# Two-layer modulated network with state-space, pooling and gated feed-forward blocks

A Trainium2 kernel in Tile, and a series of changes to it. Each change is traced through the code, then its result is given.

The kernel runs a state-space stage and then, in `main`, a GLU, a gated feed-forward block, a pooling block and a second feed-forward block. Weight pieces stream by DMA into three `st` buffers, and the scalar and vector engines split each into F16 high and low parts in a ring of four slots (the low part of the first piece lies in `G`), which the tensor engine multiplies three ways into PSUM. Each branch result is scaled into `ym` by `sums`, which also collects squares in `acc`. `norms` turns them into reciprocal roots with `rsqrt2`, and `chain` adds the normalised branch to `x` and forms the next block's input. The code runs under a manual schedule, with data dependences and slot releases tracked per tile; generators in `fins` delay the evacuation of most matmul groups.

## The inputs

The reference program's inputs, by name, type and shape:

~~~text
x: float32 [1, 256, 2048]
c: float32 [1, 2048]
ctx: float32 [1, 256, 2048]
c_ctx: float32 [2048]
ada_w: float32 [2, 2048, 12288]
ada_b: float32 [2, 12288]
norm_g: float32 [2, 4, 2048]
s5_lam_re: float32 [1, 2, 128, 64]
s5_lam_im: float32 [1, 2, 128, 64]
s5_log_step: float32 [1, 2, 128]
s5_b_re: float32 [1, 2, 128, 64, 16]
s5_b_im: float32 [1, 2, 128, 64, 16]
s5_c_re: float32 [1, 2, 128, 16, 64]
s5_c_im: float32 [1, 2, 128, 16, 64]
s5_d: float32 [1, 2048]
s5_glu_w: float32 [1, 2048, 4096]
pool_w: float32 [1, 4, 512, 512]
pool_scale: float32 [1, 2048]
ffn_up: float32 [2, 2048, 11264]
ffn_conv: float32 [2, 3, 11264]
ffn_conv_b: float32 [2, 11264]
ffn_down: float32 [2, 5632, 2048]
~~~

## The kernel

This version passes the check below. Parts that the changes do not touch are left out, as marked.

~~~python
import concourse.bass as bass
from concourse import mybir
F16 = mybir.dt.float16
F32 = mybir.dt.float32
I32 = mybir.dt.int32
AF = mybir.ActivationFunctionType
OP = mybir.AluOpType
PSUM = bass.MemoryType.PSUM
DRAM = bass.MemoryType.DRAM
P = 128
NT = 16
SEQ = 256
NG = 128
HG = 64
NFF = 44
WS = 128.0
EPS = 1e-6
MAGIC = 12582912.0
C_ID, C_BO, C_ON, C_MK, C_SEL, C_E = 0, 128, 256, 384, 400, 408
C_N = C_E + 1024
Q_AB, Q_NG, Q_CB, Q_PS, Q_D, Q_C = 0, 192, 320, 496, 512, 528
Q_N = Q_C + 32
ORDER = """
# ... lines 24 to 36 left out
class Net:
    def __init__(self, tc, A):
        self.tc, self.nc, self.A = tc, tc.nc, A
    def tt(self, out, a, b, op):
        self.nc.vector.tensor_tensor(out=out, in0=a, in1=b, op=op)
    def mul(self, out, a, b):
        self.tt(out, a, b, OP.mult)
    def add(self, out, a, b):
        self.tt(out, a, b, OP.add)
    def sub(self, out, a, b):
        self.tt(out, a, b, OP.subtract)
    def ts(self, out, a, s1, op0, s2=None, op1=None):
        if op1 is None:
            self.nc.vector.tensor_scalar(out, a, s1, None, op0)
        else:
            self.nc.vector.tensor_scalar(out, a, s1, s2, op0, op1)
    def stt(self, out, a, s, b, op0, op1):
        self.nc.vector.scalar_tensor_tensor(out, a, s, b, op0, op1)
    def act(self, out, a, f, scale=1.0, bias=0.0):
        if isinstance(bias, float) and bias == 0.0:
            self.nc.scalar.activation(out, a, f, scale=scale)
        else:
            self.nc.scalar.activation(out, a, f, bias=bias, scale=scale)
    def copy(self, out, a, scale=1.0):
        self.act(out, a, AF.Copy, scale)
    def mm(self, out, l, r, start, stop):
        self.nc.tensor.matmul(out, l, r, start=start, stop=stop)
    def rsqrt(self, y, a, t):
        yi = y.bitcast(I32)
        ti = t.bitcast(I32)
        self.ts(ti, a.bitcast(I32), 1, OP.logical_shift_right)
        self.ts(yi, ti, -1.0, OP.mult, 1597463007.0, OP.add)
        for _ in range(3):
            self.stt(t, y, -0.5, y, OP.mult, OP.mult)
            self.mul(t, t, a)
            self.stt(y, t, 1.5, y, OP.add, OP.mult)
# ... lines 73 to 170 left out
    PART = (
# ... lines 172 to 176 left out
    def units(self):
        for i, (m, c0, n) in enumerate(self.PART[:8]):
            kn = 2048 // n
            for k in range(0, NT, kn):
                yield i, k, kn
    def feed(self, n=1):
        for _ in range(n):
            if self.todo:
                self.feed1()
    def feed1(self):
# ... lines 187 to 196 left out
        if k0 == 0:
            self.gv = self.mst.tile([P, nq], F32, tag="sm", name=f"gv{part}")
        for k in range(kn):
            for q in range(4):
                self.mm(
                    self.gv[32 * q : 32 * q + 32, :],
                    self.cpad[:, k0 + k, :],
                    w[:, k, q * nq : (q + 1) * nq],
                    k0 + k == 0,
                    k0 + k == NT - 1,
                )
        if k0 + kn == NT:
            self.full = part
    def finish(self):
        if self.full is None:
            return
        i = self.full
        self.full = None
        m, c0, n = self.PART[i]
        nq = n // 4
        nb = nq // 128
        rows = self.small.tile([P, nq], F32, tag="rows", name=f"rows{i}")
        self.copy(rows, self.gv)
        pc = self.mst.tile([P, nb, 8], F32, tag="bc", name=f"gc{i}")
        for b in range(nb):
            self.mm(pc[:, b, :], rows[:, b * 128 : (b + 1) * 128], self.con[:, C_SEL : C_SEL + 8], True, True)
        j0, nj = c0 // 128, n // 128
        ab = self.par[:, Q_AB + m * 16 + j0 : Q_AB + m * 16 + j0 + nj].rearrange("p (q b) -> p q b", q=4)
        pv = self.small.tile([P, 2, 4, nb], F32, tag="pcs", name=f"pcs{i}")
        self.copy(pv, pc.rearrange("p b (r q) -> p r q b", r=2))
        self.nc.gpsimd.tensor_tensor(
            out=self.mod[:, m, :, j0 : j0 + nj].rearrange("p r (q b) -> p r q b", q=4),
            in0=pv,
            in1=ab[:, None].to_broadcast([P, 2, 4, nb]),
            op=OP.add,
        )
    def stream(self):
        A, half = self.A, lambda a: [a[:, :2048], a[:, 2048:]]
        self.pieces = []
        for i in range(NT):
            self.pieces += half(A["glu"][i])
        for l in range(2):
            a, b = half(A["up"][l, 0]), half(A["up"][l, 1])
            self.pieces += [a[0], b[0], a[1], b[1]]
            for i in range(2, NFF):
                self.pieces += half(A["up"][l, i])
            for j in range(NT):
                d = A["down"][l, j]
                self.pieces += [d[:, 0:2048], d[:, 2048:4096], d[:, 4096:5632]]
        self.piece = self.loaded = self.highs = self.lows = 0
        self.ring = [[t[:, i * 1024 : (i + 1) * 1024].bitcast(F16) for t in (self.WH, self.WL)] for i in range(4)]
        self.low0 = self.G[:, 10240:11264].bitcast(F16)
    def load(self):
        q = self.loaded
        if q < len(self.pieces):
            self.loaded += 1
            self.nc.sync.dma_start(self.st[q % 3][:, : self.pieces[q].shape[-1]], self.pieces[q])
    def parts(self, q):
        n = self.pieces[q].shape[-1]
        hi, lo = self.ring[q % 4]
        return self.st[q % 3][:, :n], hi[:, :n], (lo if q else self.low0)[:, :n]
    def high(self, p):
        while self.highs <= p and self.highs < len(self.pieces):
            w, hi, lo = self.parts(self.highs)
            self.highs += 1
            self.copy(hi, w, WS)
    def ensure(self, p):
        while self.lows <= p and self.lows < len(self.pieces):
            self.high(self.lows)
            w, hi, lo = self.parts(self.lows)
            self.lows += 1
            self.stt(lo, w, WS, hi, OP.mult, OP.subtract)
            self.load()
    def take(self):
        self.piece += 1
        return self.parts(self.piece - 1)[1:]
    def prods(self, ps, hi, lo, vh, vl, first, last):
        self.mm(ps, hi, vh, first, False)
        self.mm(ps, hi, vl, False, False)
        self.mm(ps, lo, vh, False, last)
    def half_pair(self, ps, k0):
        hi, lo = (t.rearrange("p (k v n) -> p k v n", k=8, v=2) for t in self.take())
        for v in range(2):
            for k in range(8):
                self.prods(ps[v], hi[:, k, v], lo[:, k, v], self.uh(k0 + k), self.ul(k0 + k), k0 + k == 0, k0 + k == NT - 1)
    def uh(self, k):
        return self.zh[k // 8][:, k % 8]
    def ul(self, k):
        return self.zl[k // 8][:, k % 8]
    def glu0(self):
        self.pg0 = [self.mst.tile([P, SEQ], F32, tag=tg, name=f"pg0_{tg}") for tg in ("sm", "bc")]
        self.half_pair(self.pg0, 0)
    def run(self):
# ... lines 290 to 294 left out
        with tc.tile_pool(name="const", bufs=1) as cp, tc.tile_pool(name="mst", bufs=1, space=PSUM) as self.mst, tc.manual_schedule():
            self.con = cp.tile([P, C_E], F32, name="con")
            self.par = cp.tile([P, Q_N], F32, name="par")
            self.cpad = cp.tile([P, NT, 32], F32, name="cpad")
            self.mod = cp.tile([P, 12, 2, NT], F32, name="mod")
            self.Z = cp.tile([P, 4096], F32, name="Z")
            self.st = [cp.tile([P, 2048], F32, name=f"st{i}") for i in range(4)]
            self.G = cp.tile([P, 12288], F32, name="G")
            self.XW = cp.tile([P, 8192], F32, name="XW")
            self.X, self.WL = self.XW[:, 0:4096], self.XW[:, 4096:8192]
            self.Y = cp.tile([P, 4160], F32, name="Y")
            self.WH = cp.tile([P, 4096], F32, name="WH")
# ... lines 307 to 312 left out
            sg = cp.tile([P, NT, 2], F32, name="sg")
# ... lines 314 to 321 left out
    def s5(self):
        tc, nc, A = self.tc, self.nc, self.A
        con, par = self.con, self.par
        with tc.tile_pool(name="s5c", bufs=1) as cp, tc.tile_pool(name="tb", bufs=2) as tb, tc.tile_pool(
            name="small", bufs=1
        ) as self.small, tc.tile_pool(name="s5y", bufs=1, space=PSUM) as pp, tc.tile_pool(name="s5tr", bufs=2, space=PSUM) as ptr:
# ... lines 328 to 330 left out
            Z = [self.Z[:, i * 2048 : (i + 1) * 2048] for i in range(2)]
            U = self.Y.rearrange("p (g k) -> p g k", k=64)
            Bb = self.WH[:, 0:3072].rearrange("p (v x) -> p v x", v=3)
            TA = self.WH[:, 3072:4032].rearrange("p (k v g) -> p k v g", k=5, v=3)
            QX = cp.tile([P, 3, 8, HG], F32, name="QX")
            QY = self.st[3][:, 0:1536].rearrange("p (v s g) -> p v s g", v=3, s=8)
            QO = cp.tile([P, 3, 8, HG], F32, name="QO")
            ab = cp.tile([P, 2, NG], F32, name="ab")
            fr = cp.tile([P, 3, NG], F32, name="fr")
            rst = cp.tile([P, 2, 32], F32, name="rst")
            ck = cp.tile([P, 4, HG], F32, name="ck")
            gsc = cp.tile([P, 4, 4], F32, name="gsc")
# ... lines 343 to 354 left out
            def pos_lo(x):
                v = x.rearrange("p g (r j) -> p (g r) j", j=8)
                self.add(v, v, pos[:, 0:256][:, :, None].to_broadcast([P, 256, 8]))
            def pos_hi(x, tab):
                v = x.rearrange("p g (r j) -> p g r j", j=8)
                self.add(v, v, tab.rearrange("p (g x) -> p g x", g=64)[:, :, None, :].to_broadcast([P, 64, 4, 8]))
            def stats(x, v):
                st = ptr.tile([P, 16, 32], F32, tag="tr", name=f"st{v}")
                for h in range(2):
                    sq = e[4 + h].rearrange("p (g k) -> p g k", k=32)
                    self.act(sq, x[:, h * 64 : (h + 1) * 64], AF.Square)
                    for k in range(4):
                        self.mm(st, con[:, C_BO : C_BO + 128], sq[:, k * 16 : (k + 1) * 16], h == 0 and k == 0, h == 1 and k == 3)
                return st
            def stats2(sts):
                a = self.small.tile([P, 2, 32], F32, name="ra")
                t = self.small.tile([P, 2, 32], F32, name="rt")
                for v in range(2):
                    nc.vector.tensor_reduce(a[:, v], sts[v].rearrange("p g k -> p k g"), mybir.AxisListType.X, OP.add)
                self.ts(a, a, EPS, OP.add)
                self.rsqrt(rst, a, t)
            def rbc(v):
                return rst[:, v][:, None, :].to_broadcast([P, 64, 32])
# ... lines 378 to 381 left out
            def disc1():
                yield from self.exp(dt, ls, w[:, 3], w[:, 4])
                self.mul(th, li, dt)
                self.mul(w[:, 7], lr, dt)
            def disc2():
                gens = [
                    self.sincos(ab[:, 1], ab[:, 0], th, w[:, 3], w[:, 4], w[:, 5], w[:, 6]),
                    self.exp(mg, w[:, 7], v3[:, 0], v3[:, 1]),
                ]
                while gens:
                    for g in list(gens):
                        if next(g, 0) == 0:
                            gens.remove(g)
                    yield 1
# ... lines 396 to 430 left out
            def powers(h, pw):
                t = tb.tile([P, 2, 4, HG], F32, tag="t", name=f"pt{h}")
# ... lines 433 to 449 left out
            def q_b(QB, pw):
                for lo, s in ((0, 7), (64, 0)):
                    nc.gpsimd.memset(QB[lo : lo + 64, 0, s], 0.0)
                    nc.gpsimd.memset(QB[lo : lo + 64, 1:3, s], 1.0)
                self.copy(QB[0:64, :, 0:7], pw[0:64, 1:4, 6::-1])
                self.copy(QB[64:128, :, 1:8], pw[64:128, 1:4, 0:7])
            def q_o(pw):
                self.copy(QO[0:64], pw[0:64, 1:4])
                self.copy(QO[64:128], pw[64:128, 1:4, ::-1])
            def q_a(pw):
                self.ts(TA[:, 0, 0:2], pw[:, 0:2, 7], 0.0, OP.add)
                t = self.small.tile([P, 2, HG], F32, name="qat", tag="sc1")
                for k in range(5):
                    if k < 4:
                        re, im = TA[:, k, 0], TA[:, k, 1]
                        self.mul(t[:, 0], re, re)
                        self.mul(t[:, 1], im, im)
                        self.stt(TA[:, k + 1, 1], re, 2.0, im, OP.mult, OP.mult)
                        self.sub(TA[:, k + 1, 0], t[:, 0], t[:, 1])
                    self.ts(TA[:, k, 2], TA[:, k, 1], -1.0, OP.mult)
            def gsc4(q, r, l):
                return q[:, r, :, l : l + 8].rearrange("p s g -> p g s")[:, :, :, None].to_broadcast([P, 8, 8, 16])
            def c_load(h, b):
                t = self.small.tile([P, 2, 8, 16], F32, name=f"cb{h}_{b}", tag="cb", bufs=3)
                nc.gpsimd.dma_start(t, A["c"][h * 8 + b])
                self.cb[h, b] = t
# ... lines 476 to 478 left out
            def b_ops(h, b, QB, Bk, Bt):
# ... lines 480 to 482 left out
                Cz = self.small.tile([P, 4, 2, 2, 32], F32, name=f"Cz{h}_{b}", tag="Cz", bufs=2)
# ... lines 484 to 499 left out
            def b_turn(h, b):
                bk, bt, Cz = self.bp.pop((h, b))
                for r in range(2):
                    ps = ptr.tile([P, 8, 128], F32, tag="tr", name=f"pb{h}_{b}_{r}")
# ... lines 504 to 507 left out
                lg = ptr.tile([P, 2, 512], F32, tag="tr", name=f"lg{h}_{b}")
# ... lines 509 to 520 left out
                L = lag[b]
                self.copy(L[:, 7:15].rearrange("p s c -> p (s c)"), lg[:, 1, 0:128])
                self.copy(L[:, 0:7].rearrange("p s c -> p (s c)"), lg[:, 0, 0:112])
                dm = self.small.tile([P, 2, 16], F32, name=f"dm{h}_{b}", tag="dm", bufs=2)
# ... lines 525 to 529 left out
            def s_unit(h, b, Bt):
                bt = Bt.rearrange("p (g r x) -> p g r x", g=8, r=2)
                ps = ptr.tile([P, 8, 2, 64], F32, tag="tr", name=f"pS{h}_{b}")
                for g in range(8):
                    u = U[:, b * 8 + g].rearrange("p (v k) -> p v k", v=2)
                    for r in range(2):
                        self.mm(ps[0:64, g, r], bt[:, g, r, 0:64], u, True, True)
                        self.mm(ps[64:128, g, r], bt[:, g, r, 64:128], u[:, :, ::-1], True, True)
                    if g == 3:
                        yield 1
                self.copy(St[:, 1:64, :, b * 8 : b * 8 + 8].rearrange("p k r g -> p g r k"), ps[:, :, :, 0:63])
            def tree(ga, gb):
                n, st = 16, 2
                ng = gb - ga
                for lev in range(5):
# ... lines 545 to 547 left out
                    A_ = TA[:, lev, 0, ga:gb][:, None, None, :].to_broadcast([P, n, 2, ng])
                    B_ = TA[:, lev, 1:3, ga:gb][:, None].to_broadcast([P, n, 2, ng])
                    t = [tb.tile([P, n, 2, ng], F32, tag="t", name=f"tr{self.nst}_{i}") for i in range(2)]
# ... lines 551 to 560 left out
            def scan():
                A_ = TA[:, 0, 0][:, None, :].to_broadcast([P, 2, HG])
                for k in range(31):
                    H = Sl[:, k]
                    t1 = self.small.tile([P, 2, HG], F32, name=f"sc1_{self.nst}", tag="sc1")
                    t2 = self.small.tile([P, 2, HG], F32, name=f"sc2_{self.nst}", tag="sc2")
# ... lines 567 to 572 left out
            def o_view(b):
                k = b % 3
                return self.G[:, k * 3072 : (k + 1) * 3072].rearrange("p (v g s c) -> p v g s c", v=3, g=8, s=8)
            Mm = [self.X[:, i * 1024 : (i + 1) * 1024] for i in range(4)] + [e[4][:, 1024:2048]]
            Hm = [QX.rearrange("p v s g -> p (v s g)")[:, i * 768 : (i + 1) * 768].rearrange("p (g v k) -> p g v k", g=8, v=3) for i in range(2)]
            def c_ops(h, b):
                cb = self.cb.pop((h, b))
                cd = self.small.tile([P, 8, 16], F32, name=f"cd{h}_{b}", tag="cd", bufs=2)
                O = o_view(b)
                l = b * 8
                def k(r):
                    c = cd if r == 0 else cb[:, r - 1]
                    self.mul(O[:, r], c[:, :, None, :].to_broadcast([P, 8, 8, 16]), gsc4(QO, r, l))
# ... lines 586 to 591 left out
            def m_turn(h, b):
                L = lag[b].rearrange("p s c -> p (s c)")
                ps = ptr.tile([P, 8, 128], F32, tag="tr", name=f"pm{h}_{b}")
                for t in range(8):
                    nc.tensor.transpose(ps[:, t], L[:, (7 - t) * 16 : (7 - t) * 16 + 128], self.ident)
                self.copy(Mm[b % 5].rearrange("p (g t c) -> p t g c", g=8, t=8), ps.rearrange("p t (g c) -> p t g c", g=8))
            def hist(b):
                Hs = Hm[b % 2]
                l = b * 8
                self.copy(Hs[0:64, :, 1:3], Sl[0:64, :, :, l : l + 8].rearrange("p k r g -> p g r k"))
                self.copy(Hs[64:128, :, 1:3], Sl[64:128, ::-1, :, l : l + 8].rearrange("p k r g -> p g r k"))
                nc.gpsimd.tensor_tensor(out=Hs[:, :, 0], in0=Hs[:, :, 1], in1=Hs[:, :, 2], op=OP.add)
            def y_unit(h, b):
                if b % 4 == 0:
                    self.yt[h, b // 4] = pp.tile([P, 1024], F32, tag="y", name=f"y{h}_{b}")
# ... lines 607 to 619 left out
            def y_out(J):
                z = tb.tile([P, 8, 8, 16], F32, tag="t", name=f"gz{J}")
                self.act(z, self.yt[J // 2, J % 2].rearrange("p (g s c) -> p s g c", g=8, s=8), AF.Gelu_apprx_tanh)
                yield 1
                ps = ptr.tile([P, 8, 4, 32], F32, tag="tr", name=f"pz{J}")
# ... lines 625 to 631 left out
            def columns(J, es):
                c = slice(4 * J, 4 * J + 4)
                for v in range(2):
                    self.stt(gsc[:, 2 * v], self.mod[:, 1, v, c], 1.0, par[:, Q_NG + 4 * J : Q_NG + 4 * J + 4], OP.add, OP.mult)
                    self.ts(gsc[:, 2 * v + 1], self.mod[:, 0, v, c], 0.0, OP.add)
                pk = ptr.tile([P, 8, 4, 4], F32, tag="tr", name=f"pk{J}")
                for g in range(8):
                    self.mm(pk[:, g], es[:, g], gsc, True, True)
                j = 32 * (J % 2)
                self.copy(ck[:, :, j : j + 32].rearrange("p v (g q) -> p v g q", g=8), pk.rearrange("p g v q -> p v g q"))
            def mod_of(h, g0, g1, v):
                t = slice(32 * (1 - v), 32 * (1 - v) + 32)
                out = U[:, g0:g1, t]
                return out, rx[:, g0:g1] if h and v == 0 else out
            def modulate(h, j, v):
                s = slice(32 * j, 32 * j + 32)
                out, src = mod_of(h, 32 * j, 32 * j + 32, v)
                c = lambda i: ck[:, 2 * v + i, s][:, :, None].to_broadcast([P, 32, 32])
                mid = src if h else out
                self.mul(mid, src, c(0))
                yield 1
                self.add(out, mid, c(1))
            def scaled(b0, b1):
                s = slice(b0 * 8, b1 * 8)
                self.mul(U[:, s, 32:64], xr[:, s], rst[:, 1][:, None, :].to_broadcast([P, (b1 - b0) * 8, 32]))
                yield 1
                self.mul(U[:, s, 0:32], cx[:, s], rst[:, 0][:, None, :].to_broadcast([P, (b1 - b0) * 8, 32]))
# ... lines 659 to 661 left out
            def inputs():
                self.mul(U[:, 0:HG, 0:32], rc, rbc(0))
                yield 1
                pos_hi(rx, tab)
                yield 1
                self.mul(rx, rx, rbc(1))
            def es_load():
                es[1] = tb.tile([P, 8, 128], F32, tag="t", name="es1")
                nc.gpsimd.dma_start(es[1], A["con"][:, C_E:].rearrange("p (g x) -> p g x", g=8))
            self.yt = {}
            pw = [pview(e[3]), pview(Z[1])]
            QB = [QX, QY]
# ... lines 674 to 676 left out
            def st(v):
                sts[v] = stats((cx, xr)[v], v)
# ... lines 679 to 731 left out
            steps = (s.split("*") for s in ORDER.split())
            for tok in (s[0] for s in steps for _ in range(int(s[1]) if len(s) > 1 else 1)):
                if tok in live:
                    if next(live[tok], 0) == 0:
# ... lines 736 to 738 left out
                if hasattr(r, "__next__"):
                    live[tok] = r
                    next(r)
            assert not any(next(r, 0) for r in live.values())
            self.feed(-self.unit % 16)
            self.finish()
    def main(self):
        tc, nc, A = self.tc, self.nc, self.A
        par, con = self.par, self.con
        with tc.tile_pool(name="m1", bufs=1) as mp, tc.tile_pool(name="tm", bufs=2) as tm, tc.tile_pool(
            name="mps", bufs=6, space=PSUM
        ) as mps:
            mst = self.mst
            x = self.X.rearrange("p (k t) -> p k t", t=SEQ)
            ym = self.Y[:, 0:4096].rearrange("p (k t) -> p k t", t=SEQ)
            ghi, glo = (self.G[:, i * 5632 : (i + 1) * 5632].bitcast(F16).rearrange("p (k t) -> p k t", t=SEQ) for i in range(2))
            acc = self.G[:, 11264:12288].rearrange("p (v t) -> p v t", v=4)
            gac = mp.tile([P, 1024], F32, name="gac")
            ring_a = [self.st[3], mp.tile([P, 2048], F32, name="ra")]
            vec = mp.tile([P, 3, NT], F32, name="vec")
            cvs = mp.tile([P, 2, 3, 88], F32, name="cvs")
            pcm = self.G[:, 11264 : 11264 + 8 * 4 + 8 * 64]
            load, high, ensure, take, prods, uh, ul = self.load, self.high, self.ensure, self.take, self.prods, self.uh, self.ul
            uf = self.Z.rearrange("p (k t) -> p k t", t=SEQ)
            cvf = cvs.rearrange("p l w t -> p (l w t)")
            nc.gpsimd.dma_start(pcm, A["pcm"])
            nc.gpsimd.dma_start(cvf, A["cv"])
            nc.gpsimd.dma_start(x, A["xcm"])
            def position():
                self.add(
# ... lines 769 to 776 left out
                )
                self.ts(cvf, cvf, 1.0 / WS, OP.mult)
            def gate(l, n, m, s):
                q = Q_NG + (l * 4 + n) * 16
                self.stt(vec[:, 0], self.mod[:, l * 6 + m, 0], s, par[:, q : q + 16], OP.mult, OP.mult)
            def scale(l, n, m):
                q = Q_NG + (l * 4 + n) * 16
                self.stt(vec[:, 1], self.mod[:, l * 6 + m, 0], 1.0, par[:, q : q + 16], OP.add, OP.mult)
            late = []
            self.hold = False
            pick = mp.tile([P, 2, 32], F32, name="pick")
            nc.gpsimd.memset(pick, 0.0)
            for r in range(2):
                nc.gpsimd.memset(pick[:, r, r : r + 1], 1.0)
            def gemv_out(m, q):
                yield 1
                self.hold = False
                if q == 0:
                    self.gr = mst.tile([P, 272], F32, tag="sm", name=f"gm{m}")
                gr = self.gr
                for j in range(4):
                    self.mm(gr[32 * j : 32 * j + 32, 0:256], pick[:, q], gac[:, j * 256 : j * 256 + 256], q == 0, q == 1)
                if q == 0:
                    return
                yield 1
                rows = tm.tile([P, 256], F32, tag="sg", name=f"gr{m}")
                self.copy(rows, gr[:, 0:256])
                yield 1
                for b in range(2):
# ... lines 806 to 814 left out
                def load(u):
                    if u < len(todo):
                        nc.sync.dma_start(ring_a[u % 2], A["ada"][base + u])
# ... lines 818 to 840 left out
            def gemv_late():
                if late and next(late[0], 0) == 0:
                    late.clear()
            def need(m):
                while self.have < m:
                    if late:
                        gemv_late()
                    else:
                        next(adv)
            def some():
                self.credit += self.rate
                gemv_late()
                while self.credit >= 1.0 and not self.hold:
                    self.credit -= 1.0
                    next(adv)
            fins = []
            def step():
                for g in list(fins):
                    if next(g, 0) == 0:
                        fins.remove(g)
            def after(more=True):
                some()
                if more:
                    ensure(self.piece + 3)
                step()
            def drain():
                while fins:
                    step()
            def pair(ps, fin, last=False):
                for k0 in (0, 8):
                    self.half_pair(ps, k0)
                    if k0:
                        fins.append(fin)
                    after(not (last and k0))
            msx = mp.tile([P, 2], F32, name="msx")
            def sums(n, i, ps, sq, s, lag=False):
                self.nq += 1
                q = acc if i == 0 else tm.tile([P, 4, SEQ], F32, tag="q", name=f"q{self.nq}", bufs=3)
                self.act(ym[:, i], ps, AF.Copy, s)
                self.act(q[:, 0], ps, AF.Square, sq)
                if n > 1:
                    self.act(q[:, 2], ym[:, i], AF.Square)
                if n == 4:
                    self.act(q[:, 3], x[:, i], AF.Square)
                yield 1
                if n > 1:
                    self.stt(q[:, 1], ym[:, i], 2.0, x[:, i], OP.mult, OP.mult)
                if i == NT - 1:
                    self.last_q = q
                elif i:
                    if lag:
                        yield 1
                    self.add(acc[:, 0:n], acc[:, 0:n], q[:, 0:n])
            self.nq = 0
            def rsqrt2(y, a, t):
                self.ts(t.bitcast(I32), a.bitcast(I32), 1, OP.logical_shift_right)
                self.ts(y.bitcast(I32), t.bitcast(I32), -1.0, OP.mult, 1597463007.0, OP.add)
                c = lambda v, i: v[:, i : i + 1]
                for k in (3.0, 12.0, 768.0):
                    for i in range(2):
                        self.ts(c(t, i), c(y, i), c(a, i), OP.mult, c(y, i), OP.mult)
                    for i in range(2):
                        self.stt(c(y, i), c(t, i), -k, c(y, i), OP.add, OP.mult)
            def norms(n):
                self.nq += 1
                def total(t, nm):
                    ps = mps.tile([P, 4, 2], F32, tag="mm", name=f"{nm}{self.nq}")
                    for v in range(n):
                        for hf in range(2):
                            self.mm(ps[:, v, hf : hf + 1], t[:, v, hf * 128 : hf * 128 + 128], self.ones[:, 0:1], True, True)
                    return ps[:, 0:n]
                sm = tm.tile([P, 4, 2], F32, tag="sa", name=f"sa{self.nq}")
                r = tm.tile([P, 2], F32, tag="r", name=f"r{self.nq}")
                w = tm.tile([P, 2, 2], F32, tag="rw", name=f"rw{self.nq}")
                t = tm.tile([P, 2, 2], F32, tag="rt", name=f"rt{self.nq}")
                bc = [pl.tile([P, SEQ], F32, tag=tg, name=f"{tg}{self.nq}bc") for pl, tg in ((mst, "bc"), (mps, "mm"))]
                dg = tm.tile([P, 2, 2, 128], F32, tag="hc", name=f"dg{self.nq}")
                for g in fins[:-1]:
                    for _ in g:
                        pass
                pa = total(acc, "pa")
                drain()
                self.ts(sm[:, 0:n], pa, 0.0, OP.add)
                self.ts(sm[:, 0], sm[:, 0], EPS, OP.add)
                if n == 4:
                    self.ts(sm[:, 3], sm[:, 3], EPS, OP.add)
                self.add(sm[:, 0:n], sm[:, 0:n], total(self.last_q, "pq"))
                if n == 4:
                    self.ts(msx, sm[:, 3], 0.0, OP.add)
                def spread(v):
                    for hf in range(2):
                        self.ts(dg[:, v, hf], self.ident, w[:, v, hf : hf + 1], OP.mult, -0.25, OP.mult)
                    for hf in range(2):
                        self.mm(bc[v][:, hf * 128 : hf * 128 + 128], self.ones, dg[:, v, hf], True, True)
                c = lambda v, i: v[:, i : i + 1]
                rsqrt2(w[:, 0], sm[:, 0], t[:, 0])
                spread(0)
                if n == 1:
                    return bc
                self.ts(r, w[:, 0], -1.0 / 8192.0, OP.mult)
                for i in range(2):
                    self.ts(c(t[:, 0], i), c(sm[:, 2], i), c(r, i), OP.mult, c(sm[:, 1], i), OP.add)
                for i in range(2):
                    self.ts(c(msx, i), c(t[:, 0], i), c(r, i), OP.mult, c(msx, i), OP.add)
                rsqrt2(w[:, 1], msx, t[:, 1])
                spread(1)
                return bc
            def chain(bc, sh, parted=True):
                parts = [(0, 1), (1, 2)] + [(i, i + 2) for i in range(2, NT, 2)]
                tl = {}
                def op_t(a, b):
                    self.mul(ym[:, a:b], ym[:, a:b], bc[0][:, None, :].to_broadcast([P, b - a, SEQ]))
                def op_x(a, b):
                    self.add(x[:, a:b], x[:, a:b], ym[:, a:b])
                def op_r(a, b):
                    t = uf[:, a:b]
                    if parted:
                        t = tl[a] = tm.tile([P, 2, SEQ], F32, tag="u", name=f"u{self.nq}_{a}", bufs=3)
                    self.mul(t[:, : b - a], x[:, a:b], bc[1][:, None, :].to_broadcast([P, b - a, SEQ]))
                    for i in range(a, b):
                        self.act(t[:, i - a], t[:, i - a], AF.Identity, vec[:, 1, i : i + 1], sh[:, i : i + 1])
                    if parted:
                        self.copy(self.zh[a // 8][:, a % 8 : a % 8 + b - a], t[:, : b - a])
                def op_lo(a, b):
                    if not parted:
                        return
                    s = slice(a % 8, a % 8 + b - a)
                    self.sub(self.zl[a // 8][:, s], tl.pop(a)[:, : b - a], self.zh[a // 8][:, s])
                op_t(*parts[0])
                for s, ab in enumerate(parts):
                    op_x(*ab)
                    if s + 1 < len(parts):
                        op_t(*parts[s + 1])
                    op_r(*ab)
                    if s:
                        op_lo(*parts[s - 1])
                        yield parts[s - 1][1]
                op_lo(*parts[-1])
                yield NT
            def glu_fin(i, ps):
                sg = tm.tile([P, SEQ], F32, tag="sg", name=f"sg{i}")
                self.act(sg, ps[1], AF.Sigmoid, 1.0 / WS)
                self.stt(sg, ps[0], 1.0 / WS, sg, OP.mult, OP.mult)
                yield 1
                yield from sums(4, i, sg, 1.0, vec[:, 0, i : i + 1])
            def glu_job(i):
                ps = [mps.tile([P, SEQ], F32, tag="mm", name=f"pg{i}_{v}") for v in range(2)]
                pair(ps, glu_fin(i, ps), i == NT - 1)
            def up_fin(l, i, pv):
                h = tm.tile([P, 2, SEQ], F32, tag="hc", name=f"hc{l}_{i}")
                c = lambda v: v * NFF + i
                cv = lambda k, v: cvs[:, l, k, c(v) : c(v) + 1]
                for v in range(2):
                    self.act(h[:, v], pv[v], AF.Identity, cv(1, v), par[:, Q_CB + l * 88 + c(v) : Q_CB + l * 88 + c(v) + 1])
                for v in range(2):
                    self.stt(h[:, v, 1:SEQ], pv[v][:, 0 : SEQ - 1], cv(0, v), h[:, v, 1:SEQ], OP.mult, OP.add)
                for v in range(2):
                    self.stt(h[:, v, 0 : SEQ - 1], pv[v][:, 1:SEQ], cv(2, v), h[:, v, 0 : SEQ - 1], OP.mult, OP.add)
                yield 1
                self.act(h[:, 1], h[:, 1], AF.Silu)
                self.mul(h[:, 0], h[:, 0], h[:, 1])
                yield 1
                self.copy(ghi[:, i], h[:, 0])
                self.sub(glo[:, i], h[:, 0], ghi[:, i])
            def up_first(l, bc, sh):
                p0 = self.piece
                self.piece += 4
                ensure(p0 + 1)
                pv = [mps.tile([P, SEQ], F32, tag="mm", name=f"pf{l}_{v}") for v in range(4)]
                k = 0
                for done in chain(bc, sh):
                    while k < done:
                        if k % 8 == 0:
                            ws = [[t.rearrange("p (k n) -> p k n", k=8) for t in self.parts(p0 + k // 4 + i)[1:]] for i in range(2)]
                        for i in range(2):
                            hi, lo = ws[i]
                            for v in range(2):
                                w = slice(v * 128, v * 128 + 128)
                                prods(pv[2 * i + v], hi[:, k % 8, w], lo[:, k % 8, w], uh(k), ul(k), k == 0, k == NT - 1)
                        k += 1
                        if k == 2:
                            ensure(p0 + 2)
                            high(p0 + 3)
                        if k == 6:
                            ensure(p0 + 3)
                ensure(p0 + 5)
                for i in range(2):
                    fins.append(up_fin(l, i, pv[2 * i : 2 * i + 2]))
                after()
            def up_job(l, i):
                ps = [mps.tile([P, SEQ], F32, tag="mm", name=f"pu{l}_{i}_{v}") for v in range(2)]
                pair(ps, up_fin(l, i, ps))
            def down_job(l, j):
                ps = mps.tile([P, SEQ], F32, tag="mm", name=f"pd{l}_{j}")
                for f0 in (0, 16, 32):
                    hi, lo = (t.rearrange("p (k n) -> p k n", n=128) for t in take())
                    for k in range(hi.shape[1]):
                        f = f0 + k
                        prods(ps, hi[:, k], lo[:, k], ghi[:, f], glo[:, f], f == 0, f == NFF - 1)
                    if f0 == 32:
                        if j == 0:
                            need(l * 6 + 5)
                            gate(l, 3, 5, 1.0 / WS)
                        fins.append(sums(3 - 2 * l, j, ps, 1.0 / WS, vec[:, 0, j : j + 1]))
                        if j == NT - 1:
                            break
                    after()
            def ffn(l, bc, rates):
                self.rate = rates[0]
                up_first(l, bc, self.mod[:, l * 6 + 3, 0])
                for i in range(2, NFF):
                    up_job(l, i)
                self.rate = rates[1]
                for j in range(NT):
                    if j == NT - 1:
                        self.rate = 0.0
                    down_job(l, j)
            mem = [self.G[:, i * 2048 : (i + 1) * 2048] for i in range(5)]
            band = mem[3].rearrange("p (h g t) -> p h g t", h=2, g=4)
            wp = [mem[i].rearrange("p (k n) -> p k n", k=4) for i in (0, 1, 2, 1)]
            vts = [mem[i][:, j : j + 1024].rearrange("p (h n) -> p h n", h=2) for i in (4, 0) for j in (0, 1024)]
            def pool_load():
                nc.sync.dma_start(mem[0], A["pool"][0])
                nc.sync.dma_start(mem[1], A["pool"][1])
                nc.sync.dma_start(mem[3], A["band"])
                nc.sync.dma_start(mem[2], A["pool"][2])
            def pooling(bc):
                need(8)
                self.mul(vec[:, 2], self.mod[:, 8, 0], par[:, Q_NG + 80 : Q_NG + 96])
                self.mul(vec[:, 2], vec[:, 2], par[:, Q_PS : Q_PS + 16])
                out = chain(bc, self.mod[:, 6, 0], False)
                done = 0
                def ahead(n):
                    nonlocal done
                    while done < min(n, NT):
                        done = next(out)
                def first(g):
                    ahead(4 * g + 4)
                    pv = [mps.tile([P, 512], F32, tag="mm", name=f"pp{g}_{h}") for h in range(2)]
                    for k in range(4):
                        for h in range(2):
                            self.mm(pv[h], uf[:, 4 * g + k, h * 128 : h * 128 + 128], wp[g][:, k], k == 0, k == 3)
                    if g == 1:
                        nc.sync.dma_start(mem[1], A["pool"][3])
                    ahead(8 if g == 0 else NT)
                    if g:
                        some()
                        some()
                    if g == 1:
                        ensure(self.piece + 3)
                    for h in range(2):
                        self.copy(vts[g][:, h], pv[h])
                def second(g):
                    vt = vts[g]
                    for o in range(4):
                        ps = mps.tile([P, SEQ], F32, tag="mm", name=f"py{g}_{o}")
                        for h, a, first, last in ((0, 120, True, False), (1, 120, False, True), (0, 0, True, True)):
                            t = slice(a, 256 if a else 120)
                            self.mm(ps[:, t], vt[:, h, o * 128 : o * 128 + 128], band[:, h, g, t], first, last)
                        i = g * 4 + o
                        fins.append(sums(3, i, ps, par[:, Q_PS + i : Q_PS + i + 1], vec[:, 2, i : i + 1], True))
                        if i < NT - 1:
                            step()
                first(0)
                first(1)
                second(0)
                first(2)
                second(1)
                second(2)
                first(3)
                second(3)
            while self.loaded < self.lows + 3:
                load()
            ensure(3)
            need(2)
            position()
            gate(0, 1, 2, 1.0)
            self.rate = 1.45
            for i in range(NT):
                if i == NT - 2:
                    self.rate = 0.0
                if i:
                    glu_job(i)
                else:
                    self.half_pair(self.pg0, 8)
                    fins.append(glu_fin(0, self.pg0))
                    after()
            need(4)
            scale(0, 2, 4)
            bc = norms(4)
            ffn(0, bc, (1.4, 1.5))
            pool_load()
            need(7)
            scale(1, 0, 1)
            bc = norms(3)
            self.rate = 0.5
            pooling(bc)
            self.rate = 0.0
            need(10)
            scale(1, 2, 4)
            bc = norms(3)
            ffn(1, bc, (0.5, 0.5))
            bc = norms(1)
            for i in range(0, NT, 2):
                self.mul(ym[:, i : i + 2], ym[:, i : i + 2], bc[0][:, None, :].to_broadcast([P, 2, SEQ]))
                self.add(x[:, i : i + 2], x[:, i : i + 2], ym[:, i : i + 2])
                nc.sync.dma_start(A["out"][:, i : i + 2], x[:, i : i + 2])
def prep(inputs):
    import numpy as np
    f = {k: np.asarray(v) for k, v in inputs.items()}
    D = {}
    col = lambda a: np.moveaxis(a.reshape(a.shape[:-1] + (-1, 128)), -1, 0)
    gam = np.arange(128).reshape(4, 4, 8).transpose(0, 2, 1).reshape(128)
    def ck(a):
        return a.reshape(32, 8, 128, 16)[:, :, gam].transpose(1, 3, 2, 0).reshape(128, 128, 32)
    x = f["x"][0]
    D["xck"] = ck(x)
# ... lines 1158 to 1161 left out
    def enc(n):
        a = np.arange(n, dtype=np.float32)[:, None] * om[None]
        return np.concatenate([np.sin(a), np.cos(a)], -1).astype(np.float32)
    er, ec = enc(4), enc(64)
    r_ck = np.broadcast_to(er.T.reshape(64, 16, 4)[gam[:64]].transpose(1, 0, 2)[None], (8, 16, 64, 4)).reshape(128, 256)
# ... lines 1167 to 1180 left out
    t = np.arange(256)
    band = np.zeros((256, 4, 256), np.float32)
    for g in range(4):
        w = 2 << g
        lo, hi = np.clip(t - w // 2, 0, 255), np.clip(t + w // 2 - 1, 0, 255)
        band[:, g] = ((t[:, None] >= lo) & (t[:, None] <= hi)) / (hi - lo + 1).astype(np.float32) - np.eye(256)
    D["band"] = band.reshape(2, 128, 4, 256).transpose(1, 0, 2, 3).reshape(128, 2048)
    for g in range(8):
        con[:, C_E + g * 128 : C_E + (g + 1) * 128] = (pi[:, None] // 16 == g) & (pi[:, None] % 16 == pi[None] % 16)
# ... lines 1190 to 1223 left out
def kernel(**inputs):
# ... lines 1225 to 1230 left out
    A = {k: nc.dram_tensor(k, v.shape, mybir.dt.from_np(v.dtype), kind="ExternalInput").ap() for k, v in arrays.items()}
    A["out"] = nc.dram_tensor("out_0_dram", (128, 16, 256), F32, kind="ExternalOutput").ap()
# ... lines 1233 to 1238 left out
~~~

## The check

Each version is built for the chip and then run in the instruction-level simulator with its race detector on. The run must end, and the outputs must be finite and agree with the reference within bounds. A version can fail by a data race (a PSUM bank conflict among them), a semaphore race, a deadlock, NaN or inf, wrong values, a read of memory that it has not written, or a refusal by the build. The simulator fills memory that was never written with NaN and refuses most reads of bytes that still belong to an earlier tile. Tile gives a tile its slot at its first write; tiles of one tag take their slots in the order in which the code first writes them, while other ready work may be reordered; a deadlock over slots is found when the kernel is built.

## Change 1, to the kernel above

~~~diff
--- before.py
+++ after.py
@@ -901,7 +901,7 @@
                         self.ts(c(t, i), c(y, i), c(a, i), OP.mult, c(y, i), OP.mult)
                     for i in range(2):
                         self.stt(c(y, i), c(t, i), -k, c(y, i), OP.add, OP.mult)
-            def norms(n):
+            def norms(n, meanwhile=None):
                 self.nq += 1
                 def total(t, nm):
                     ps = mps.tile([P, 4, 2], F32, tag="mm", name=f"{nm}{self.nq}")
@@ -929,7 +929,7 @@
                     self.ts(msx, sm[:, 3], 0.0, OP.add)
                 def spread(v):
                     for hf in range(2):
-                        self.ts(dg[:, v, hf], self.ident, w[:, v, hf : hf + 1], OP.mult, -0.25, OP.mult)
+                        self.ts(dg[:, v, hf], self.ident, w[:, v, hf : hf + 1], OP.mult, -0.5, OP.mult)
                     for hf in range(2):
                         self.mm(bc[v][:, hf * 128 : hf * 128 + 128], self.ones, dg[:, v, hf], True, True)
                 c = lambda v, i: v[:, i : i + 1]
@@ -937,7 +937,7 @@
                 spread(0)
                 if n == 1:
                     return bc
-                self.ts(r, w[:, 0], -1.0 / 8192.0, OP.mult)
+                self.ts(r, w[:, 0], -0.5, OP.mult)
                 for i in range(2):
                     self.ts(c(t[:, 0], i), c(sm[:, 2], i), c(r, i), OP.mult, c(sm[:, 1], i), OP.add)
                 for i in range(2):
~~~

The change scales the diagonal in spread by -0.5 instead of -0.25, takes r as -0.5 times w[:, 0] instead of -1/8192, and gives norms an unused meanwhile argument. Two things are to be checked: whether the factor rsqrt2 leaves in w, times -0.5 and self.ones, puts the plain reciprocal root in bc, and whether r holds that same root when msx is formed.

`for k in (3.0, 12.0, 768.0)` forms t = y·a·y and y = (t − k)·y. With n as the plain Newton value, the steps leave −2n, 16n and −8192n, so `w[:, 0]` is −8192 times the root. The kernel above sends 0.25 · 8192 = 2048 times the root through `self.ones`, and its `bc[0]` has to equal its plain-root `r`, so each entry of `self.ones` is 1/2048. Now 4096 times the root goes in, and `bc` holds twice the root.

`r` becomes −0.5 · −8192 = 4096 times the root. `msx` adds r·(r·`sm[:, 2]` + `sm[:, 1]`) to the mean of x², which is the mean square of x + 4096·root·ym. `op_x` writes x + 2·root·ym. The ym² term of `msx` is too large by 4096², so even the doubled `bc[1]` is far too small and `op_r` passes on little but the shift `sh`.

The closing `norms(1)` returns after `spread(0)`, and its doubled `bc[0]` goes straight into the `x` sent to `A["out"]`. The output values are wrong.

Verdict: it gives wrong values.

Result: the version gave wrong values.

~~~text
output 0 (1, 256, 2048): relative error 7.473e-01 (under 2e-2 is asked for); farthest at (0, 148, 508): 6.903936386108398 for -1.2917752265930176
~~~

## Change 2, to the kernel above

~~~diff
--- before.py
+++ after.py
@@ -901,7 +901,7 @@
                         self.ts(c(t, i), c(y, i), c(a, i), OP.mult, c(y, i), OP.mult)
                     for i in range(2):
                         self.stt(c(y, i), c(t, i), -k, c(y, i), OP.add, OP.mult)
-            def norms(n):
+            def norms(n, meanwhile=None):
                 self.nq += 1
                 def total(t, nm):
                     ps = mps.tile([P, 4, 2], F32, tag="mm", name=f"{nm}{self.nq}")
@@ -929,7 +929,7 @@
                     self.ts(msx, sm[:, 3], 0.0, OP.add)
                 def spread(v):
                     for hf in range(2):
-                        self.ts(dg[:, v, hf], self.ident, w[:, v, hf : hf + 1], OP.mult, -0.25, OP.mult)
+                        self.ts(dg[:, v, hf], self.ident, w[:, v, hf : hf + 1], OP.mult, -1024.0, OP.mult)
                     for hf in range(2):
                         self.mm(bc[v][:, hf * 128 : hf * 128 + 128], self.ones, dg[:, v, hf], True, True)
                 c = lambda v, i: v[:, i : i + 1]
@@ -937,7 +937,7 @@
                 spread(0)
                 if n == 1:
                     return bc
-                self.ts(r, w[:, 0], -1.0 / 8192.0, OP.mult)
+                self.ts(r, w[:, 0], -0.5, OP.mult)
                 for i in range(2):
                     self.ts(c(t[:, 0], i), c(sm[:, 2], i), c(r, i), OP.mult, c(sm[:, 1], i), OP.add)
                 for i in range(2):
~~~

The change scales the diagonal in spread by -1024.0 instead of -0.25, takes r as -0.5 times w[:, 0] instead of -1/8192, and gives norms an unused meanwhile argument. Two things are to be checked: whether the factor rsqrt2 leaves in w, times -1024.0 and self.ones, puts the plain reciprocal root in bc, and whether r holds that same root when msx is formed.

The loop over k = 3, 12, 768 in `rsqrt2` leaves −2, 16 and then −8192 times the Newton value in y. The kernel above sends 0.25 · 8192 = 2048 times the root through `self.ones` and needs `bc[0]` equal to its plain-root `r`, so an entry of `self.ones` is 1/2048. With −1024.0 the diagonal is 8388608 times the root, and `bc` is 4096 times the root.

`r` is −0.5 · −8192 = 4096 times the root, the same multiple as `bc[0]`. `msx` therefore is the mean square of the x that `op_x` writes, but that x is x + 4096·root·ym.

`spread(1)` uses the same factor, so `bc[1]` is 4096 times the plain root of `msx`. `op_r` multiplies x by it, applies `vec[:, 1]` and `sh` without any clamp, and copies t into `self.zh`, the F16 high part whose remainder `op_lo` puts in `self.zl`. F16 ends at 65504, just under 16 · 4096 = 65536, so a modulated value of 16 becomes inf. Among the 16 · 128 · 256 = 524288 values of the first `chain`, one such extreme is enough. Should none occur, `up_fin` multiplies two values that are each, where the gate is positive, about 4096 times too large, and there the F16 `ghi` overflows for a proper product above about 0.004.

Verdict: it produces NaN or inf.

Result: the version produced NaN or inf.

~~~text
NonfiniteError: Z_67 has 1 nonfinite elements, 0.00152587890625%
~~~

## Change 3, to the kernel above

~~~diff
--- before.py
+++ after.py
@@ -937,7 +937,7 @@
                 spread(0)
                 if n == 1:
                     return bc
-                self.ts(r, w[:, 0], -1.0 / 8192.0, OP.mult)
+                self.ts(r, w[:, 0], -0.5, OP.mult)
                 for i in range(2):
                     self.ts(c(t[:, 0], i), c(sm[:, 2], i), c(r, i), OP.mult, c(sm[:, 1], i), OP.add)
                 for i in range(2):
~~~

The change computes r in norms as -0.5 times w[:, 0] instead of -1/8192 times it, and leaves spread alone. Two things are to be checked: whether -0.5 cancels the factor that the three steps of rsqrt2 leave in w[:, 0], and whether msx, built from r, sm[:, 2] and sm[:, 1], is the mean square of the x that chain forms with bc[0].

`rsqrt2` computes y = (y·a·y − k)·y for k = 3, 12 and 768. Relative to the plain Newton value the result is scaled by −2, then 16, then −8192. `w[:, 0]` is therefore −8192 times the root, and −0.5 leaves 4096 times the root in `r`. Nothing cancels the remaining 4096.

`sums` stores 2·ym·x in `q[:, 1]`, ym² in `q[:, 2]` and, for n = 4, x² in `q[:, 3]`. The two loops after `r` compute `msx` + r·(r·`sm[:, 2]` + `sm[:, 1]`), the mean square of x + r·ym. With this `r` it describes x + 4096·root·ym. `spread` is unchanged, so `bc[0]` is the plain root and `op_x` writes x + root·ym.

The ym² part of `msx` is thus 4096² = 16777216 times too large. `bc[1]` shrinks accordingly, and `op_r` gives the next block a nearly vanished x plus the shift `sh`. This happens in the first `norms(4)` and in both `norms(3)`, where `msx` is also carried on. Both feed-forward branches and the pooling branch are computed from wrong inputs, and the output is wrong.

Verdict: it gives wrong values.

Result: the version gave wrong values.

~~~text
output 0 (1, 256, 2048): relative error 4.570e-01 (under 2e-2 is asked for); farthest at (0, 98, 508): 2.073580741882324 for -2.9278407096862793
~~~

## Change 4, to the kernel above

~~~diff
--- before.py
+++ after.py
@@ -901,7 +901,7 @@
                         self.ts(c(t, i), c(y, i), c(a, i), OP.mult, c(y, i), OP.mult)
                     for i in range(2):
                         self.stt(c(y, i), c(t, i), -k, c(y, i), OP.add, OP.mult)
-            def norms(n):
+            def norms(n, meanwhile=None):
                 self.nq += 1
                 def total(t, nm):
                     ps = mps.tile([P, 4, 2], F32, tag="mm", name=f"{nm}{self.nq}")
@@ -925,6 +925,8 @@
                 if n == 4:
                     self.ts(sm[:, 3], sm[:, 3], EPS, OP.add)
                 self.add(sm[:, 0:n], sm[:, 0:n], total(self.last_q, "pq"))
+                if meanwhile:
+                    meanwhile()
                 if n == 4:
                     self.ts(msx, sm[:, 3], 0.0, OP.add)
                 def spread(v):
@@ -1140,10 +1142,23 @@
             scale(1, 2, 4)
             bc = norms(3)
             ffn(1, bc, (0.5, 0.5))
-            bc = norms(1)
+            out = [None] * NT
+            def ahead_of(i):
+                ps = mps.tile([P, 512], F32, tag="mm", name=f"xo{i}")
+                self.mm(ps, self.ident, x[:, i : i + 2], True, False)
+                return ps
+            def xs():
+                for i in (0, 4, 8):
+                    out[i] = ahead_of(i)
+            bc = norms(1, xs)
+            out[12] = ahead_of(12)
             for i in range(0, NT, 2):
                 self.mul(ym[:, i : i + 2], ym[:, i : i + 2], bc[0][:, None, :].to_broadcast([P, 2, SEQ]))
-                self.add(x[:, i : i + 2], x[:, i : i + 2], ym[:, i : i + 2])
+                if out[i] is None:
+                    self.add(x[:, i : i + 2], x[:, i : i + 2], ym[:, i : i + 2])
+                else:
+                    self.mm(out[i], self.ident, ym[:, i : i + 2], False, True)
+                    self.copy(x[:, i : i + 2], out[i].rearrange("p (v t) -> p v t", v=2))
                 nc.sync.dma_start(A["out"][:, i : i + 2], x[:, i : i + 2])
 def prep(inputs):
     import numpy as np
~~~

The change adds a meanwhile hook to norms and forms four of the eight final residual sums in PSUM with identity matmuls. Two things are to be checked: whether the six mm slots serve pa, pq and the four held xo tiles without waiting on a later release, and whether each closing matmul adds ym onto the x that ahead_of left in its tile.

`mps` has `bufs=6`, and a [P, 512] F32 tile is 2048 bytes, one bank. In the last `norms`, n is 1, so `bc[1]` is never written and takes no slot; `bc[0]` lies in `mst`. Older `pd` tiles are read before `pa`, by the `step()` that `after()` runs in `down_job`. The "mm" first writes then run: last `pd`, `pa`, `pq`, `xo0`, `xo4`, `xo8`, which is six. `xo12` is the seventh, and the readers of the last `pd`, `pa` and `pq` (`drain()`, the `ts` into `sm`, the `add`) all precede `meanwhile()`. No later release is needed.

`ahead_of` multiplies `self.ident` by `x[:, i : i + 2]` with start True; the closing matmul has start False. The Trainium skill's page "PSUM — Partial Sum Buffer" says that a starting matmul clears bits only in its own bank and that a later one adds where the bit is set. Each xo tile owns its bank, so ym is added onto x.

`op_x` in `chain` was the last writer of x, since `sums` writes `ym`. The `mul` by `bc[0]` precedes the closing matmul, and the `copy` into x precedes the DMA.

Verdict: it passes the check.

Result: the version passed the check.

## Change 5, on top of change 4

This one passes the check and is taken as given; a later change starts from it.

~~~diff
--- before.py
+++ after.py
@@ -243,6 +243,8 @@
             for j in range(NT):
                 d = A["down"][l, j]
                 self.pieces += [d[:, 0:2048], d[:, 2048:4096], d[:, 4096:5632]]
+            if l == 0:
+                self.pieces += [A["pool"][g] for g in range(4)]
         self.piece = self.loaded = self.highs = self.lows = 0
         self.ring = [[t[:, i * 1024 : (i + 1) * 1024].bitcast(F16) for t in (self.WH, self.WL)] for i in range(4)]
         self.low0 = self.G[:, 10240:11264].bitcast(F16)
@@ -759,7 +761,6 @@
             cvs = mp.tile([P, 2, 3, 88], F32, name="cvs")
             pcm = self.G[:, 11264 : 11264 + 8 * 4 + 8 * 64]
             load, high, ensure, take, prods, uh, ul = self.load, self.high, self.ensure, self.take, self.prods, self.uh, self.ul
-            uf = self.Z.rearrange("p (k t) -> p k t", t=SEQ)
             cvf = cvs.rearrange("p l w t -> p (l w t)")
             nc.gpsimd.dma_start(pcm, A["pcm"])
             nc.gpsimd.dma_start(cvf, A["cv"])
@@ -947,7 +948,7 @@
                 rsqrt2(w[:, 1], msx, t[:, 1])
                 spread(1)
                 return bc
-            def chain(bc, sh, parted=True):
+            def chain(bc, sh):
                 parts = [(0, 1), (1, 2)] + [(i, i + 2) for i in range(2, NT, 2)]
                 tl = {}
                 def op_t(a, b):
@@ -955,17 +956,12 @@
                 def op_x(a, b):
                     self.add(x[:, a:b], x[:, a:b], ym[:, a:b])
                 def op_r(a, b):
-                    t = uf[:, a:b]
-                    if parted:
-                        t = tl[a] = tm.tile([P, 2, SEQ], F32, tag="u", name=f"u{self.nq}_{a}", bufs=3)
+                    t = tl[a] = tm.tile([P, 2, SEQ], F32, tag="u", name=f"u{self.nq}_{a}", bufs=3)
                     self.mul(t[:, : b - a], x[:, a:b], bc[1][:, None, :].to_broadcast([P, b - a, SEQ]))
                     for i in range(a, b):
                         self.act(t[:, i - a], t[:, i - a], AF.Identity, vec[:, 1, i : i + 1], sh[:, i : i + 1])
-                    if parted:
-                        self.copy(self.zh[a // 8][:, a % 8 : a % 8 + b - a], t[:, : b - a])
+                    self.copy(self.zh[a // 8][:, a % 8 : a % 8 + b - a], t[:, : b - a])
                 def op_lo(a, b):
-                    if not parted:
-                        return
                     s = slice(a % 8, a % 8 + b - a)
                     self.sub(self.zl[a // 8][:, s], tl.pop(a)[:, : b - a], self.zh[a // 8][:, s])
                 op_t(*parts[0])
@@ -1059,39 +1055,36 @@
                     down_job(l, j)
             mem = [self.G[:, i * 2048 : (i + 1) * 2048] for i in range(5)]
             band = mem[3].rearrange("p (h g t) -> p h g t", h=2, g=4)
-            wp = [mem[i].rearrange("p (k n) -> p k n", k=4) for i in (0, 1, 2, 1)]
             vts = [mem[i][:, j : j + 1024].rearrange("p (h n) -> p h n", h=2) for i in (4, 0) for j in (0, 1024)]
-            def pool_load():
-                nc.sync.dma_start(mem[0], A["pool"][0])
-                nc.sync.dma_start(mem[1], A["pool"][1])
-                nc.sync.dma_start(mem[3], A["band"])
-                nc.sync.dma_start(mem[2], A["pool"][2])
             def pooling(bc):
                 need(8)
                 self.mul(vec[:, 2], self.mod[:, 8, 0], par[:, Q_NG + 80 : Q_NG + 96])
                 self.mul(vec[:, 2], vec[:, 2], par[:, Q_PS : Q_PS + 16])
-                out = chain(bc, self.mod[:, 6, 0], False)
+                out = chain(bc, self.mod[:, 6, 0])
                 done = 0
                 def ahead(n):
                     nonlocal done
                     while done < min(n, NT):
                         done = next(out)
                 def first(g):
-                    ahead(4 * g + 4)
                     pv = [mps.tile([P, 512], F32, tag="mm", name=f"pp{g}_{h}") for h in range(2)]
+                    hi, lo = (t.rearrange("p (k n) -> p k n", k=4) for t in take())
                     for k in range(4):
+                        i = 4 * g + k
+                        ahead(i + 1)
                         for h in range(2):
-                            self.mm(pv[h], uf[:, 4 * g + k, h * 128 : h * 128 + 128], wp[g][:, k], k == 0, k == 3)
-                    if g == 1:
-                        nc.sync.dma_start(mem[1], A["pool"][3])
-                    ahead(8 if g == 0 else NT)
+                            vh, vl = (v[:, h * 128 : h * 128 + 128] for v in (uh(i), ul(i)))
+                            self.mm(pv[h], vh, hi[:, k], k == 0, False)
+                            self.mm(pv[h], vh, lo[:, k], False, False)
+                            self.mm(pv[h], vl, hi[:, k], False, k == 3)
+                    ahead(4 * g + 8)
                     if g:
                         some()
                         some()
-                    if g == 1:
-                        ensure(self.piece + 3)
                     for h in range(2):
-                        self.copy(vts[g][:, h], pv[h])
+                        self.copy(vts[g][:, h], pv[h], 1.0 / WS)
+                    if g > 1:
+                        ensure(self.piece + 3 - g)
                 def second(g):
                     vt = vts[g]
                     for o in range(4):
@@ -1108,9 +1101,11 @@
                 second(0)
                 first(2)
                 second(1)
+                first(3)
                 second(2)
-                first(3)
+                ensure(self.piece + 1)
                 second(3)
+                ensure(self.piece + 2)
             while self.loaded < self.lows + 3:
                 load()
             ensure(3)
@@ -1131,7 +1126,7 @@
             scale(0, 2, 4)
             bc = norms(4)
             ffn(0, bc, (1.4, 1.5))
-            pool_load()
+            nc.sync.dma_start(mem[3], A["band"])
             need(7)
             scale(1, 0, 1)
             bc = norms(3)
~~~

## Change 6, to the kernel above

~~~diff
--- before.py
+++ after.py
@@ -929,7 +929,7 @@
                     self.ts(msx, sm[:, 3], 0.0, OP.add)
                 def spread(v):
                     for hf in range(2):
-                        self.ts(dg[:, v, hf], self.ident, w[:, v, hf : hf + 1], OP.mult, -0.25, OP.mult)
+                        self.ts(dg[:, v, hf], self.ident, w[:, v, hf : hf + 1], OP.mult, -0.5, OP.mult)
                     for hf in range(2):
                         self.mm(bc[v][:, hf * 128 : hf * 128 + 128], self.ones, dg[:, v, hf], True, True)
                 c = lambda v, i: v[:, i : i + 1]
~~~

The change scales the diagonal that spread builds by -0.5 instead of -0.25 and leaves r in norms as it was. Two things are to be checked: whether the factor rsqrt2 leaves in w, times -0.5 and self.ones, puts the plain reciprocal root in bc, and whether bc[0] and r stand for the same root, so that msx describes the x that chain writes.

`rsqrt2` repeats t = y·a·y, y = (t − k)·y with k = 3, 12 and 768, which scales the Newton value by −2, 16 and −8192. In the kernel above the diagonal is 0.25 · 8192 = 2048 times the root, and `bc[0]` has to match the plain root in `r`, so an entry of `self.ones` is 1/2048. With −0.5 the diagonal is 4096 times the root, and every column of `bc[0]` and `bc[1]` is twice the reciprocal root.

`r` is still `w[:, 0]` times −1/8192, the plain root. `msx` is formed as the mean square of x + root·ym. `op_x` adds ym already multiplied by `bc[0]`, so it writes x + 2·root·ym. The two stand for different sums, and the carried `msx` no longer describes x when the next `norms(3)` extends it.

`op_r` then multiplies this x by a doubled root of the wrong mean square, so each block's input is off as well. The final `norms(1)` returns after `spread(0)` and doubles the last branch in the x sent to `A["out"]`. The output is wrong.

Verdict: it gives wrong values.

Result: the version gave wrong values.

~~~text
output 0 (1, 256, 2048): relative error 5.184e-01 (under 2e-2 is asked for); farthest at (0, 41, 856): 9.382673263549805 for 4.225143909454346
~~~

## Change 7, on top of change 5

~~~diff
--- before.py
+++ after.py
@@ -1081,10 +1081,10 @@
                     if g:
                         some()
                         some()
+                    if g == 1:
+                        ensure(self.piece + 3)
                     for h in range(2):
-                        self.copy(vts[g][:, h], pv[h], 1.0 / WS)
-                    if g > 1:
-                        ensure(self.piece + 3 - g)
+                        self.copy(vts[g][:, h], pv[h])
                 def second(g):
                     vt = vts[g]
                     for o in range(4):
@@ -1101,11 +1101,9 @@
                 second(0)
                 first(2)
                 second(1)
+                second(2)
                 first(3)
-                second(2)
-                ensure(self.piece + 1)
                 second(3)
-                ensure(self.piece + 2)
             while self.loaded < self.lows + 3:
                 load()
             ensure(3)
~~~

The change copies pv into vts unscaled, restores a single ensure(self.piece + 3) at g == 1, and runs second(2) before first(3). Two things are to be checked: whether the WS factor left in pv cancels in sums and norms to within the bounds, EPS included, and whether ensure at g == 1 spares the ring slots of pool pieces still to be read.

`high` writes `self.copy(hi, w, WS)` and `ensure` puts w·WS − hi in lo, so pv is 128 times the product. Unscaled, `ym` and `q[:, 1]` carry 128, and `q[:, 0]` and `q[:, 2]` carry 16384. The root in `norms` carries 1/128, so `bc[0]`·ym and r·(r·`sm[:, 2]` + `sm[:, 1]`) lose the factor. EPS acts as 1e-6/16384, which moves the root by about 5e-7/m for an unscaled mean square m. That reaches 2e-2 only for m of about 2.5e-5 or less, far below what inputs normalised to unit rms give unless the pool weights or the `Q_PS` scales, whose values are not printed, are tiny.

The stream holds 32 + 88 + 48 = 168 pieces before the pool pieces 168 to 171. The last `after()` of `ffn(0)` runs with `self.piece` at 167, so pieces up to 170 are converted. `first(0)` and `first(1)` take 168 and 169. Then `ensure(self.piece + 3)` is `ensure(173)`, which writes 171, 172 and 173 into slots 3, 0 and 1.

Slots 0 and 1 held 168 and 169, whose matmuls are already issued and tracked. Slot 2 keeps 170 for `first(2)`, and slot 3 holds 171 for `first(3)`. `up_first` starts at 172 and refills slots 2 and 3 only after both. `second(2)` reads `vts[2]`, which `first(2)` wrote, and each of its PSUM tiles is read in the `step()` that follows, so running it before `first(3)` changes no value and holds no slot.

Verdict: it passes the check.

Result: the version passed the check.

## Change 8, on top of change 4

~~~diff
--- before.py
+++ after.py
@@ -931,7 +931,7 @@
                     self.ts(msx, sm[:, 3], 0.0, OP.add)
                 def spread(v):
                     for hf in range(2):
-                        self.ts(dg[:, v, hf], self.ident, w[:, v, hf : hf + 1], OP.mult, -0.25, OP.mult)
+                        self.ts(dg[:, v, hf], self.ident, w[:, v, hf : hf + 1], OP.mult, -1024.0, OP.mult)
                     for hf in range(2):
                         self.mm(bc[v][:, hf * 128 : hf * 128 + 128], self.ones, dg[:, v, hf], True, True)
                 c = lambda v, i: v[:, i : i + 1]
~~~

The change scales the diagonal that spread builds by -1024.0 instead of -0.25 and leaves r in norms as it was. Two things are to be checked: whether the factor rsqrt2 leaves in w, times -1024.0 and self.ones, puts the plain reciprocal root in bc, and whether bc[0] and r stand for the same root, so that msx describes the x that chain writes.

`rsqrt2` runs k = 3, 12, 768 and leaves −2, 16 and finally −8192 times the Newton value in y. The version it starts from feeds 0.25 · 8192 = 2048 times the root into `self.ones` and needs `bc[0]` equal to the plain root in `r`, so an entry of `self.ones` is 1/2048. With −1024.0 the diagonal is 8388608 times the root, and `bc` is 4096 times the root.

`r` stays the plain root, so `msx` is the mean square of x + root·ym. `op_x` writes x + 4096·root·ym, whose branch part is 4096 times what `msx` assumes. `spread(1)` adds its own 4096 to `bc[1]`.

In the first `chain`, `op_r(0, 1)` multiplies the two: the branch part of t is 4096 · 4096 = 16777216 times its proper size. It is copied into `self.zh`, the F16 high part whose remainder `op_lo` puts in `self.zl`, and F16 ends at 65504. A branch term well above 65504/16777216 = 0.0039 in size after modulation becomes inf, and a normalised branch has such terms already in that first column block unless its gate is near zero. The 4096-fold `bc[0]` of the closing `norms(1)` is a further fault, but it comes long after this copy.

Verdict: it produces NaN or inf.

Result: the version produced NaN or inf.

~~~text
NonfiniteError: Z_67 has 30734 nonfinite elements, 93.792724609375%
~~~
